# A change to a kernel

A Trainium2 kernel in raw Bass. Each change is traced through the code before it is run; then its result is given, and at the end why.

## The inputs

From the reference program:

~~~python
D_MODEL = 2048
BATCH = 1
SEQ = 256
DEPTH = 1
N_META = 16
CONV_W = D_MODEL // 2
N_CONV_GROUPS = 16
CONV_K = 3
RWKV_W = D_MODEL // 2
HEAD_N = 64
N_RWKV_HEADS = RWKV_W // HEAD_N
DECAY_LORA = 96
AAA_LORA = 96
GATE_LORA = 256
D_FF = 5632
FFN_K = 3
RMS_EPS = 1e-6
GN_EPS = 64e-5
DECAY_SCALE = math.exp(-0.5)
CONV_COLS = 3 * CONV_W
RWKV_COLS = 3 * RWKV_W + DECAY_LORA + AAA_LORA + GATE_LORA
IN_COLS = CONV_COLS + RWKV_COLS
N_MIXERS = 4
HEAD_DIM = 64
N_HEADS = D_MODEL // HEAD_DIM
N_KV_HEADS = N_HEADS // 4
GQA_GROUP = N_HEADS // N_KV_HEADS
WINDOW = 128
Q_BLOCK = 128
DIFF_HEADS = D_MODEL // (2 * HEAD_DIM)
DIFF_V_DIM = 2 * HEAD_DIM
HGRN_HEAD_DIM = 128
HGRN_HEADS = D_MODEL // HGRN_HEAD_DIM
HGRN_CHUNK = 64
IDX_HEADS = 16
IDX_DIM = 64
TOPK_MAX = 256
CONV_WIDTH = 3
NUM_BUCKETS = 32
MAX_DISTANCE = 128
N_SWA = len(range(0, DEPTH, N_MIXERS))
N_DIFF = len(range(1, DEPTH, N_MIXERS))
N_HGRN = len(range(2, DEPTH, N_MIXERS))
SWA_IN = sum(SWA_SPLITS)
def setup_inputs(seed=0):
    out = dict(first_inputs(seed))
    for name, value in second_inputs(seed + 1).items():
        if name != "x":
            out[name + "_2"] = value
    return out
def setup_inputs(seed=0):
    import zlib
    import numpy as np
    out = dict(_drawn_inputs(seed))
    spreads = {}
    factors = {'w_decay_up': 8.0, 'k_k': 7.489, 'ln_x_b': 3.223, 'swa_sinks_2': 5.346}
    for name, (base, spread) in spreads.items():
        noise = np.random.default_rng([zlib.crc32(name.encode()), seed]).standard_normal(out[name].shape)
        drawn = base * np.exp(spread * noise) if base else spread * noise
        out[name] = __import__('jax').numpy.asarray(drawn.astype(out[name].dtype))
    for name, factor in factors.items():
        out[name] = (out[name] * factor).astype(out[name].dtype)
    return out
~~~

## The kernel

This version passes the check below. Parts that the changes do not touch are left out, as marked.

~~~python
import math
from contextlib import ExitStack
import numpy as np
import concourse.bass as bass
from concourse import mybir
F32 = mybir.dt.float32
F32R = mybir.dt.float32r
ALU = mybir.AluOpType
ACT = mybir.ActivationFunctionType
P = 128
D = 2048
KT = D // P
# ... lines 13 to 18 left out
RT = RW // P
HEAD = 64
# ... lines 21 to 44 left out
                  ("a0", RT), ("k_k", RT), ("k_a", RT), ("r_k", RT), ("ln_w", RT), ("ln_b", RT),
                  ("conv_w", 3 * RT), ("conv_ffn", 3 * FT), ("conv_ffn2", 6 * FT)]:
    VEC[_name] = _n
    _n += _w
N_VEC = _n
C = 64
CHUNK_LENGTHS = [64, 64, 64, 64, 16]
# ... lines 52 to 58 stand in the diff
        SLOT[_c, _name] = len(SLOT)
# ... lines 60 to 66 stand in the diff
FILL, USED, ENDED = {}, {}, {}
_n = 0
for (_c, _name), _s in SLOT.items():
    _k = HALVES_OF[_c].get(_name, 0)
    FILL[_s] = range(_n, _n + _k)
    USED[_s] = [FIRST_FILL + x // 2 for x in range(_n, _n + _k) if x % 2]
    for _x in range(_n, _n + _k):
# ... lines 74 to 102 left out
def program(nc, d):
    with ExitStack() as ctx:
        def sem(name):
            return ctx.enter_context(nc.semaphore(name))
# ... lines 107 to 112 left out
        def persistent(name, shape, dt=F32):
            t = at(name, shape, dt, base[0])
            size = 4 * int(np.prod(shape[1:]))
# ... lines 116 to 138 left out
        def region(name, shape, offset, dt=F32):
            return at(name, shape, dt, R + offset)
# ... lines 141 to 147 left out
        ycl = region("ycl", [P, RT, LG], 91072, F32R)
        cum = region("cum", [P, RT, L], 99328)
        pe1 = region("pe1", [P, RT, C + 1], 108032)
        pinv = region("pinv", [P, RT, C], 110112)
        fac = [region("fac0", [P, RT, 2, C], 112160), region("fac1", [P, RT, 2, C], 116256)]
        bk = region("bk", [P, RT, 2, C], 120352)
        lmask = region("lmask", [P, 6, C], 124448)
# ... lines 155 to 161 stand in the diff
        sw = region("sw", [P, RT, L], 136128)
        reset = region("reset", [P, L], 144832)
        zd = region("zd", [P, 4, L], 147904)
        wdu = region("wdu", [LORA, RW], 152256)
        aup = region("aup", [LORA, RW], 156352)
        table = region("table", [32, N_HEADS], 82816)
        onehot = region("onehot", [32, 384], 160448)
# ... lines 169 to 171 left out
        def chunk_buffer(name):
            t = region(name, [P, RT, C], _o[0])
            _o[0] += 4 * RT * C
# ... lines 175 to 183 left out
        tt = at("tt", [P, RT, C], F32, LENT)
        tn = at("tn", [P, RT, C], F32, LENT + 4 * RT * C)
        qb = at("qb", [P, RT, C], F32, LENT + 8 * RT * C)
        zb = at("zb", [P, RT, C], F32, LENT + 12 * RT * C)
        st = region("st", [P, RT, C], 52224)
# ... lines 189 to 192 left out
        ysq = [region("ysq", [P, RT, C], 95200)] * 3 + [kt, bt]
# ... lines 194 to 221 left out
        for name, shape in (("sinks", [P, N_HEADS]), ("nsinks", [P, N_HEADS]), ("negmax", [P, 2, 2, 2]),
                            ("rowsum", [P, 2, 2, 2]), ("rdenom", [P, 2, 2, 2])):
            small.append(at(name, shape, F32, _o[0]))
            _o[0] += 4 * int(np.prod(shape[1:]))
        sinks, nsinks, negmax, rowsum, rdenom = small
        mix2 = region("mix2", [P, KT, SEQ], 52224)
        ps = ctx.enter_context(nc.psum_tensor("ps", [P, 8, 512], F32))
# ... lines 229 to 262 left out
        kt_ready, vb_ready, bt_ready, tn_ready, tt_ready = (sem("kt_ready"), sem("vb_ready"), sem("bt_ready"),
                                                            sem("tn_ready"), sem("tt_ready"))
        am_ready, q_done, q_ready, dn_done, dt_done = (sem("am_ready"), sem("q_done"), sem("q_ready"), sem("dn_done"),
                                                       sem("dt_done"))
        z_done, zb_ready, u_done, u_ready, s_done, st_ready, y_done, y_ready = (
            sem("z_done"), sem("zb_ready"), sem("u_done"), sem("u_ready"), sem("s_done"), sem("st_ready"),
# ... lines 269 to 276 stand in the diff
        nsinks_ready, sink_ready, s_ready, sc_ready, p_ready, sum_ready, pn_ready = (
            sem("nsinks_ready"), sem("sink_ready"), sem("s_ready"), sem("sc_ready"), sem("p_ready"), sem("sum_ready"),
            sem("pn_ready"))
        p_turned, pt_ready, o_done, o_high, o_low = (sem("p_turned"), sem("pt_ready"), sem("o_done"),
                                                     sem("o_high"), sem("o_low"))
        G0, n = {}, 0
# ... lines 283 to 294 left out
        OUTPUTS = ("w_out", "down", "out2")
# ... lines 296 to 314 left out
            return [(b, m * b, m) for b in range(parts)]
        root_column, inverse_column = root[:, 0:3], root[:, 4:7]
        XSPLIT = {"w_in": 0, "gate_up": 1, "in2": 2, "up2": 3}
        PAIRS = D_FF // 512
        OUT_PARTS = [(0, 0, 1024), (0, 1024, D), (1, 0, 1024), (1, 1024, 1536), (1, 1536, D)]
        N_RC = len(CHUNK_LENGTHS)
# ... lines 321 to 326 stand in the diff
            return sum(LEVELS[:c]) + l + 1
        def inner(c, l):
            return sum(LEVELS[:c]) - c + l
        def turned_level(c, l):
            return sum(LEVELS[:c]) - c + l + 1
        def not_last(c, l):
            return sum(LEVELS[:c]) - 2 * c + l
        def bank(b):
            return ps[:, b, :].rearrange("p (f t) -> p f t", f=RT)
        def halves(b):
            return ps[:, b:b + 2, 0:4 * C].rearrange("p b (f t) -> p b f t", f=4)
        def by_half(tiles):
            return tiles.rearrange("p (b f) t -> p b f t", b=2)
        def grams(b):
            return ps[:, b:b + 2, :].rearrange("p b (f x t) -> p (b f) x t", f=4, x=2)
        HEAD_ROWS = [slice(0, HEAD), slice(HEAD, P)]
        block = ctx.enter_context(nc.Block())
        @block.sync
        def _(sp):
            def tiles_in(j):
                sp.dma_start(h[:, 2 * j:2 * j + 2, :], d["ht"][:, 2 * j:2 * j + 2, :]).then_inc(h_landed[j], 16)
            constants = [(ones, "ones", consts), (table, "table", consts), (onehot, "onehot", consts),
                         (maskrow, "maskrow", consts), (ident, "ident", consts), (bones, "bones", consts),
                         (aup, "aup", lora_landed), (wdu, "wdu", lora_landed), (reset, "reset", lora_landed),
                         (lmask, "lmask", lora_landed), (gmask, "gmask", lora_landed), (identc, "identc", lora_landed),
                         (center, "center", lora_landed)]
# ... lines 353 to 389 left out
        def _(pool):
# ... lines 391 to 397 left out
            for s, (name, n) in enumerate(SUMS):
# ... lines 399 to 423 left out
                for c, m in enumerate(CHUNK_LENGTHS):
                    t0 = T0[c]
# ... lines 426 to 430 left out
                    if m < C:
# ... lines 432 to 439 left out
        def _(act):
            def high(n, slot):
# ... lines 442 to 448 left out
                act.activation(wh[:, slot], raw[:, slot], ACT.Copy).then_inc(high_ready, 1)
# ... lines 450 to 456 left out
            def square(src, index, n):
                if index >= 2:
                    act.wait_ge(sq_added, index - 1)
                act.activation(sq[:, index % 2, 0:n], src, ACT.Square).then_inc(sq_ready, 1)
            def take_root(name):
                act.wait_ge(ss_done, SUM[name] + 1)
                if name in OUTPUTS:
                    n = TOKENS[name]
                    b, _, m = token_parts(name)[-1]
                    act.activation(root_column[0:m, 0:b + 1], ps[0:m, 0:b + 1, 0], ACT.Sqrt, scale=1.0 / D,
# ... lines 467 to 469 left out
                    act.activation(rstd_post[:, 0:n], ps[:, 2, 0:n], ACT.Copy).then_inc(rstd_ready, 1)
                    return
                for b, col, t, n in sum_parts(name):
                    last = act.activation(root[:, t:t + n], ps[:, b, col:col + n], ACT.Sqrt, scale=1.0 / D, bias=eps[:, 0:1])
                last.then_inc(root_ready, 1)
            def x_tile(name, k, t0, gain):
                n = TOKENS[name]
                act.activation(x_halves(name)[0][:, k, 0:n], h[:, k, t0:t0 + n], ACT.Copy, scale=vcol(gain, k)).then_inc(x_high, 1)
                if FIRST[name]:
                    square(h[:, k, t0:t0 + n], SQ0[name] + k, n)
            def opening(name, tile):
                first = FIRST[name]
                for c in range(8):
# ... lines 483 to 485 left out
                    if c == 0 and first == 0:
                        act.wait_ge(half_landed, 16)
                        act.activation(wh[:, 0, 0], raw[:, 0, 0], ACT.Copy).then_inc(half_high, 1)
# ... lines 489 to 495 left out
                    if c == 0:
                        act.wait_ge(landed[0], 16)
                        act.activation(wh[:, 0, 1], raw[:, 0, 1], ACT.Copy).then_inc(high_ready, 1)
# ... lines 499 to 514 left out
            def mix_group(name, g, src, n):
                if g == 3:
                    x = OUTPUTS.index(name)
                    for k in range(4):
# ... lines 519 to 524 left out
                        else:
                            act.activation(sq_last[:, k - 2, 0:n], ps[:, 4 + k, 0:n], ACT.Square).then_inc(last_sq, 1)
                    return
                if name in WIDE:
                    b = 4 * (g % 2)
                    act.wait_ge(chunk_used, FIRST[name] + (g + 1) * CHUNKS[name])
                    act.activation(second[:], ps[:, b:b + 4, SEQ:2 * SEQ], ACT.Copy).then_inc(second_ready, 1)
# ... lines 532 to 535 left out
                for k in range(4 * g, 4 * g + 4):
                    act.activation(src[:, k, :], src[:, k, :], ACT.Copy, scale=vcol(POST_GAIN[name], k)).then_inc(gained, 1)
            def kept(name):
                return min(FIRST[name] + 4 * CHUNKS[name] + RING - 1, N_CHUNKS)
            def plain(name, evacuate, skipped=0, stops={}, ahead=0, late=0):
                first, per = FIRST[name], CHUNKS[name]
                for g in range(skipped, GROUPS[name]):
# ... lines 543 to 548 left out
                    if name in OUTPUTS and g == GROUPS[name] - 1:
                        count = min(count, per - 1)
                        act.activation(warmed[:, 2 + OUTPUTS.index(name):3 + OUTPUTS.index(name)], eps[:], ACT.Sqrt)
                    head = min(count, 1)
                    highs(start, head, start % RING)
                    if g and g - 1 not in stops:
                        evacuate(g - 1)
                    if count - head > 8:
                        more(start + head, count - head)
                    else:
                        highs(start + head, count - head, (start + head) % RING)
# ... lines 560 to 571 left out
            act.activation(warmed[:, 1:2], eps[:], ACT.Sqrt)
# ... lines 573 to 594 left out
            def lengths(half):
                act.wait_ge(pre_pe, 5 + half)
                act.activation(rkr[:, TILE_HALF[half]], ps[:, 4:8, 0:L], ACT.Sqrt).then_inc(pre_act, 1)
# ... lines 598 to 607 left out
            act.activation(rkr[:], kn[:], ACT.Square).then_inc(pre_act, 1)
# ... lines 609 to 614 left out
            def decays(c):
                n, t0 = CHUNK_LENGTHS[c], T0[c]
# ... lines 617 to 619 left out
                act.activation(pe1[:, :, 1:n + 1], cum[:, :, t0:t0 + n], ACT.Exp, scale=-DECAY_SCALE).then_inc(exp_ready, 1)
                act.activation(pinv[:, :, 0:n], cum[:, :, t0:t0 + n], ACT.Exp, scale=DECAY_SCALE).then_inc(exp_ready, 1)
# ... lines 622 to 624 left out
            highs(52, 8)
            def conv_high(half):
                act.wait_ge(yv_ready, half + 1)
                act.activation(ych[:, TILE_HALF[half]], bg[:], ACT.Copy).then_inc(y_high, 1)
            def refill(s):
                if ENDED.get(s - 2) == 9:
                    conv_high(0)
# ... lines 632 to 645 stand in the diff
                for f in range(4 * half, 4 * half + 4):
                    act.wait_ge(gate_done, f + 1)
                    act.activation(gate[:, f], ps[:, f % 4, 0:LG], ACT.Copy)
                    act.activation(gatew[:, f], ps[:, f % 4, 0:LG], ACT.Copy, scale=vcol("ln_w", f)).then_inc(gate_read, 1)
                    if f == 5:
                        conv_high(1)
            for c in range(N_RC):
                n, t0 = CHUNK_LENGTHS[c], T0[c]
                refill(SLOT[c, "gram"])
                act.wait_ge(vb_turned, c + 1)
                act.activation(vb[:], bank(4), ACT.Copy).then_inc(vb_ready, 1)
                if c < LAST:
                    act.wait_ge(b_turned, c + 1)
                    act.activation(bt[:], bank(5), ACT.Copy).then_inc(bt_ready, 1)
                refill(SLOT[c, "turn"])
                for l in range(1, LEVELS[c]):
                    act.wait_ge(q_done, inner(c, l))
                    act.activation(qb[:], bank(4), ACT.Copy).then_inc(q_ready, 1)
                    if l == 1 and c < LAST:
                        decays(c + 1)
                    if l == 2 and c < LAST:
                        act.wait_ge(k_turned, c + 1)
                        act.activation(kt[:], bank(5), ACT.Copy).then_inc(kt_ready, 1)
                    if l == 2 and c:
                        squares_of_y(c - 1)
# ... lines 671 to 674 left out
                        gates(1)
                    refill(SLOT[c, f"P{l}"])
                    if l == LEVELS[c] - 1:
                        act.wait_ge(z_done, c + 1)
                        act.activation(zb[:], bank(Z_BANK[c]), ACT.Copy).then_inc(zb_ready, 1)
                    refill(SLOT[c, f"J{l}"])
                act.wait_ge(u_done, c + 1)
# ... lines 682 to 687 stand in the diff
                    act.wait_ge(taps_done, 2)
# ... lines 689 to 696 stand in the diff
            act.activation(yrh[:, :, TA - TG:LG], yg[:, :, TA - TG:LG], ACT.Copy).then_inc(y_high, 1)
            act.dma_start(h[:], d["ht"]).then_inc(h_again, 16)
            plain("w_out", lambda g: mix_group("w_out", g, mix, LG), ahead=4, late=4)
            take_root("w_out")
            def residual_tile(name, k, t0, gain, base):
                act.wait_ge(h_ready, base + k + 1)
                x_tile(name, k, t0, gain)
            def feed_forward(name, block2):
# ... lines 705 to 711 left out
                def activated(p):
                    act.wait_ge(av_ready, p + P0 + 1)
                    act.activation(acth[:, bass.ds(p * 4, 4), :], av[:], ACT.Copy).then_inc(act_high, 1)
                def low_halves(p, half):
# ... lines 716 to 718 left out
                    act.activation(ups[half][:], ps[:, 4 * half:4 * half + 4, SEQ:2 * SEQ], ACT.Copy).then_inc(ups_ready, 1)
# ... lines 720 to 757 left out
            act.activation(vt[:, 0], ps[:, 4, :], ACT.Copy, scale=rstd_rows[:, 0:1])
            act.activation(vt[:, 1], ps[:, 5, :], ACT.Copy, scale=rstd_rows[:, 1:2]).then_inc(group_read, 1)
            highs(FIRST["in2"] + 22, 3, 2)
            highs(FIRST["in2"] + 25, 3, 1)
            def softmax_pair(i):
# ... lines 763 to 768 left out
                for e in range(2):
                    for b, cols in enumerate((slice(0, QB + 1), slice(QB + 1, SINKW))):
                        last = act.activation(pr[:, s, e, cols], sc[:, s, e, cols], ACT.Exp, scale=-1.0,
# ... lines 772 to 775 left out
            def turn_out(i):
# ... lines 777 to 779 left out
                act.activation(pt[:, i % 2].rearrange("p t q -> p (t q)"),
                               ps[:, 6:8, :].rearrange("p b n -> p (b n)")[:, 0:6 * QB], ACT.Copy).then_inc(pt_ready, 1)
            def out_high(i):
                act.wait_ge(o_done, i + 1)
                act.activation(y2h[:, i], ps[:, 7, SEQ:2 * SEQ], ACT.Copy).then_inc(o_high, 1)
# ... lines 785 to 804 left out
            def rows_of_h(t):
                act.wait_ge(h_turned, t + 1)
                act.activation(ht[:, t], ps[:, 4:8, :].rearrange("p b n -> p (b n)"), ACT.Copy).then_inc(ht_ready, 1)
            def square_rows(g, t):
                if g + t:
                    act.wait_ge(squared, 2 * g + t)
                act.activation(spent[:], ps[:, 2 * g + t, :], ACT.Square, accum_out=squares[:, t, g:g + 1]).then_inc(squared, 1)
            def squares_of_rows(g):
                if g < 3:
# ... lines 814 to 816 left out
                    if g == 2:
                        act.activation(warmed[:, 5:6], eps[:], ACT.Sqrt)
                    return
                act.wait_ge(partial_ready, 1)
                for t in range(2):
# ... lines 822 to 827 left out
                    act.activation(spread[:, t:t + 1], squares[:, t, 3:4], ACT.Sqrt, scale=1.0 / D,
# ... lines 829 to 834 left out
        def _(dve):
# ... lines 836 to 890 left out
            def plain(name, evacuate, skipped=0, stops={}, middles={}, ahead=0, late=0):
                first, per = FIRST[name], CHUNKS[name]
                for g in range(skipped, GROUPS[name]):
# ... lines 894 to 901 left out
                    head = min(count, 1)
                    lows(start, head, start % RING)
                    if g and g - 1 not in stops:
                        evacuate(g - 1)
                    if count - head > 8:
                        more(start + head, count - head)
                    elif g in middles:
                        lows(start + head, 3, (start + head) % RING)
                        middles[g]()
                        lows(start + head + 3, count - head - 3, (start + head + 3) % RING)
                    else:
                        lows(start + head, count - head, (start + head) % RING)
# ... lines 914 to 954 left out
            def keys():
                dve.wait_ge(z_ready, 3)
                for f in range(RT):
                    last = dve.tensor_scalar(kn[:, f], z[:, 4 + f, 1:L + 1], vcol("k_k", f), None, ALU.mult)
# ... lines 959 to 976 left out
            def inverse_lengths(c, half):
                n, t0 = CHUNK_LENGTHS[c], T0[c]
                part = rkr[:, TILE_HALF[half], t0:t0 + n]
                dve.wait_ge(pre_act, 9)
                dve.tensor_scalar(part, part, 1e-12, None, ALU.max).then_inc(dve_step, 1)
                dve.wait_ge(dve_step, steps.add())
                dve.reciprocal(part, part).then_inc(dve_step, 1)
                steps.add()
            def unit_keys(c):
                n, t0 = CHUNK_LENGTHS[c], T0[c]
                dve.wait_ge(dve_step, steps.n)
                dve.scalar_tensor_tensor(kn[:, :, t0:t0 + n], kn[:, :, t0:t0 + n], -1.0, rkr[:, :, t0:t0 + n], ALU.mult,
                                         ALU.mult).then_inc(dve_step, 1)
                dve.wait_ge(dve_step, steps.add())
                dve.scalar_tensor_tensor(b_[:, :, t0:t0 + n], kn[:, :, t0:t0 + n], -1.0, b_[:, :, t0:t0 + n], ALU.mult,
                                         ALU.mult).then_inc(keys_ready, 1)
            def factors(c):
                n, t0 = CHUNK_LENGTHS[c], T0[c]
# ... lines 995 to 997 left out
                if n < C:
                    dve.memset(dst[:, :, :, n:C], 0.0)
                dve.tensor_copy(pend[:, c], pe1[:, :, n])
                dve.tensor_tensor(dst[:, :, 0, 0:n], kn[:, :, t0:t0 + n], pe1[:, :, 0:n], ALU.mult)
# ... lines 1002 to 1034 left out
            inverse_lengths(0, 0)
            lows(46, 1, 2)
            inverse_lengths(0, 1)
            lows(47, 1, 3)
            unit_keys(0)
# ... lines 1040 to 1108 left out
            def refill(s, convolve=True):
                if convolve:
                    conv_rest(s)
                if s in ENDED:
                    return
                for n in (USED.get(s - 2, []) if s - 1 in ENDED else []) + USED.get(s - 1, []):
                    low(n + RING, n % RING)
# ... lines 1116 to 1119 left out
            def bonus_keys(c):
                now = slice(1 + T0[c], 1 + T0[c] + CHUNK_LENGTHS[c])
                zr = z[:, 12:20, now]
                r_k = vec[:, VEC["r_k"]:VEC["r_k"] + RT].unsqueeze(2).broadcast_to([P, RT, CHUNK_LENGTHS[c]])
# ... lines 1124 to 1126 left out
            def bonuses(c, b):
                n, now = CHUNK_LENGTHS[c], slice(1 + T0[c], 1 + T0[c] + CHUNK_LENGTHS[c])
                dve.wait_ge(bonus_done, c + 1)
                dve.tensor_tensor(z[:, 20:28, now], z[:, 20:28, now], bank(b)[:, :, 0:n], ALU.mult).then_inc(bonus_ready, 1)
            def inverse_spread(c, half):
                part = ysq[c][:, TILE_HALF[half], 0:CHUNK_LENGTHS[c]]
                dve.wait_ge(yroot_ready, c + 1)
                dve.reciprocal(part, part).then_inc(dve_step, 1)
                steps.add()
            def unit_y(c):
                n, t0 = CHUNK_LENGTHS[c], T0[c]
                dve.wait_ge(dve_step, steps.n)
                dve.tensor_tensor(kn[:, :, t0:t0 + n], kn[:, :, t0:t0 + n], ysq[c][:, :, 0:n], ALU.mult).then_inc(yn_ready, 1)
# ... lines 1140 to 1147 left out
            def gated(t0, t1, units):
                out = yg[:, :, t0 - TG:t1 - TG]
                dve.wait_ge(yn_ready, units)
                dve.tensor_tensor(out, kn[:, :, t0:t1], gatew[:, :, t0 - TG:t1 - TG], ALU.mult).then_inc(dve_step, 1)
                dve.wait_ge(dve_step, steps.add())
                dve.tensor_tensor(out, out, z[:, 20:28, 1 + t0:1 + t1], ALU.add).then_inc(yg_ready, 1)
            for c in range(N_RC):
                s = SLOT[c, "gram"]
# ... lines 1156 to 1172 left out
                refill(s)
                s = SLOT[c, "turn"]
                conv_read(s)
                dve.wait_ge(am_turned, c + 1)
                dve.tensor_tensor(tn[:], bank(7), over(identc[:], RT), ALU.add).then_inc(tn_ready, 1)
                dve.tensor_tensor(tt[:], bank(6), over(identc[:], RT), ALU.add).then_inc(tt_ready, 1)
# ... lines 1179 to 1182 left out
                refill(s)
                for l in range(1, LEVELS[c]):
                    s = SLOT[c, f"P{l}"]
# ... lines 1186 to 1190 left out
                    refill(s, False)
                    s = SLOT[c, f"J{l}"]
                    conv_read(s)
                    if l < LEVELS[c] - 1:
                        dve.wait_ge(dn_done, not_last(c, l))
                        dve.wait_ge(tn_ready, turned_level(c, l - 1))
                        dve.tensor_tensor(tn[:], tn[:], bank(5), ALU.add).then_inc(tn_ready, 1)
                    dve.wait_ge(dt_done, inner(c, l))
                    dve.wait_ge(tt_ready, level(c, l - 1))
                    dve.tensor_tensor(tt[:], tt[:], bank(6), ALU.add).then_inc(tt_ready, 1)
                    if c == LAST and l == 1:
                        bonuses(c, 4)
# ... lines 1203 to 1227 stand in the diff
                refill(s)
                s = SLOT[c, "output"]
                conv_read(s)
                if c < LAST:
                    dve.wait_ge(s_done, c + 1)
                    ends = pend[:, c].rearrange("p (b f) -> p b f", b=2).unsqueeze(3).broadcast_to([P, 2, 4, C])
                    if c:
                        dve.wait_ge(st_ready, c)
# ... lines 1236 to 1251 stand in the diff
            inverse_spread(LAST, 0)
            inverse_spread(LAST, 1)
            unit_y(LAST)
            gated(TA, L, N_RC)
            dve.wait_ge(yg_ready, 2)
            dve.wait_ge(y_high, 4)
            dve.tensor_tensor(yrl[:, :, TA - TG:LG], yg[:, :, TA - TG:LG], yrh[:, :, TA - TG:LG].bitcast(F32),
                              ALU.subtract).then_inc(y_low, 1)
            refill(s + 1)
# ... lines 1261 to 1407 left out
            def evacuate_in2(g):
                group_full("in2", g)
                r = over(rstd[:, 0:SEQ], 4)
                if g >= 2:
                    f = 4 * g - 8
                    dve.scalar_tensor_tensor(qf[:, f:f + 1, :], ps[:, 0:1, 0:SEQ], HEAD ** -0.5, over(rstd[:, 0:SEQ], 1),
                                             ALU.mult, ALU.mult).then_inc(q_first, 1)
                    ins = dve.scalar_tensor_tensor(qf[:, f + 1:f + 4, :], ps[:, 1:4, 0:SEQ], HEAD ** -0.5,
# ... lines 1416 to 1424 left out
            def head(i, e):
                return 4 * (2 * (i // 4) + e) + i % 4
            def scores(i):
# ... lines 1428 to 1431 left out
                for e in range(2):
                    rev = bias[:, head(i, e), ::-1]
                    sink = nsinks[:, head(i, e):head(i, e) + 1]
# ... lines 1435 to 1512 left out
        def _(pe):
# ... lines 1514 to 1538 left out
            def chunks_of(name, n0, slot0, parity, moving, n, rows, before=None, whole=True):
                per = CHUNKS[name]
                for c in rows:
                    if whole:
                        pe.wait_ge(low_ready, n0 + (c - rows[0] + 1))
                    slot = (slot0 + c - rows[0]) % RING
# ... lines 1545 to 1577 left out
            def square_sum(name):
                output = name in OUTPUTS
                if output:
                    pe.wait_ge(group_read, G0[name] + 3)
                if output:
                    x = OUTPUTS.index(name)
                    for k in range(2):
                        pe.wait_ge(last_sq, 2 * x + k + 1)
                        for b, t, m in token_parts(name):
                            pe.matmul(ps[0:m, b, 0:HEAD], sq_last[:, k, t:t + m], ones[:, 0:HEAD], start=(k == 0), stop=False)
                    pe.wait_ge(sq_added, SQ0[name] + SQUARES[name])
                    for b, t, m in token_parts(name):
                        last = pe.matmul(ps[0:m, b, 0:HEAD], sq_sum[:, t:t + m], ones[:, 0:HEAD], start=False, stop=True)
# ... lines 1591 to 1595 left out
                if output:
# ... lines 1597 to 1604 left out
            def whole(name, moving, halves, n, before):
# ... lines 1606 to 1610 left out
                last_group(name, halves, n)
# ... lines 1612 to 1642 left out
            def head_lengths(half):
                for i in range(4):
                    for rows in HEAD_ROWS:
                        last = pe.matmul(ps[rows, 4 + i, 0:L], bones[rows, rows], rkr[rows, 4 * half + i, :], start=True, stop=True)
# ... lines 1647 to 1698 left out
            def fill(s):
                for x in FILL[s]:
                    n, kk = FIRST_FILL + x // 2, x % 2
                    if x < 96:
                        g, k = 7 + x // 16, x % 16
                        if k == 0:
                            pe.wait_ge(front_read, g - 6)
                        (hi, lo), width = x_conv(k), LG + 2
                    else:
                        k = x - 96
                        if k == 0:
                            pe.wait_ge(gate_read, RT)
                            pe.wait_ge(y_low, 2)
                        (hi, lo), width = y_of(k), LG
                    if kk == 0:
                        pe.wait_ge(low_ready, n + 1)
                    for m in range(4):
                        if m == 2 and x < 96 and k == 0:
                            pe.wait_ge(group_read, g)
                        out = ps[:, m, 0:width]
                        w_high, w_low = wh[:, n % RING, kk, m * P:(m + 1) * P], wl[:, n % RING, kk, m * P:(m + 1) * P]
                        pe.matmul(out, w_high, hi, start=(k == 0), stop=False)
                        pe.matmul(out, w_high, lo, start=False, stop=False)
                        last = pe.matmul(out, w_low, hi, start=False, stop=(x < 96 and k == KT - 1))
                    if kk:
                        last.then_inc(chunk_used, 1)
            def head(b, f, lhs, rhs, crossed=False, start=True, stop=True, n=C, rows=C):
                for e in range(2):
                    o = 64 * (1 - e if crossed else e)
                    last = pe.matmul(ps[o:o + rows, b, C * f:C * f + n], lhs[HEAD_ROWS[e]], rhs[HEAD_ROWS[e]], start=start,
                                     stop=stop)
                return last
            def head_sum(b, f, c, lhs, rhs):
# ... lines 1732 to 1739 stand in the diff
                return head_sum(b, f, c, bones, z[:, 12 + f, 1 + T0[c]:1 + T0[c] + CHUNK_LENGTHS[c]])
            def gates(half):
                pe.wait_ge(gup_landed, 16)
                if not half:
                    pe.wait_ge(group_read, 13)
                for f in range(4 * half, 4 * half + 4):
# ... lines 1746 to 1751 left out
            def finish(c, name):
                if c == LAST and name in ("P2", "J2"):
                    gates(("P2", "J2").index(name))
                fill(SLOT[c, name])
            for c in range(N_RC):
                n, t0 = CHUNK_LENGTHS[c], T0[c]
# ... lines 1758 to 1760 left out
                if c:
                    pe.wait_ge(y_ready, c)
                else:
                    pe.wait_ge(group_read, 6)
                for part in (1, 0):
                    if c and part == 0:
                        pe.wait_ge(st_ready, c)
                    for f in (0, 4, 1, 5, 2, 6, 3, 7):
                        for e in range(2):
                            rows = HEAD_ROWS[1 - e if (f < 4) == (part == 1) else e]
                            last = pe.matmul(ps[rows, 4 + 2 * part + f // 4, P * (f % 4):P * (f % 4 + 1)],
                                             bk[HEAD_ROWS[e], f, part], now[HEAD_ROWS[e], f].rearrange("p x t -> p (x t)"),
                                             start=True, stop=True)
                    last.then_inc(gram_done, 1)
                finish(c, "gram")
                def turn_b(f):
                    return head(5, f, bk[:, f, 0], identc, f >= 4)
# ... lines 1778 to 1784 stand in the diff
                    for f in range(RT):
                        head(7, f, am[0][:, f], identc)
                        last = head(6, f, identc, am[0][:, f], True)
                    last.then_inc(am_turned, 1)
                if c == 0:
                    matrix_turned()
# ... lines 1791 to 1807 left out
                finish(c, "turn")
                for l in range(1, LEVELS[c]):
                    final = l == LEVELS[c] - 1
                    def product(f):
                        return head(4, f, am[l % 2][:, f], tn[:, f], True)
                    def z_chunk(f):
                        return head(Z_BANK[c], f, gak[:, f], vb[:, f], start=(f == 0), stop=(c == 0 and f == RT - 1))
                    def z_state(f):
                        return head(Z_BANK[c], f, now[:, f, 0], st[:, f], f < 4, start=False, stop=(f == 3))
# ... lines 1817 to 1829 left out
                    elif l == 2:
                        if c:
                            pe.wait_ge(bonus_ready, c if c < LAST else N_RC)
                        for f in range(4):
                            product(f)
                            if c < LAST:
                                k_last = turn_k(4 + f)
                        if c < LAST:
# ... lines 1838 to 1864 stand in the diff
                        if c == LAST:
                            for f in range(RT):
                                z_chunk(f)
                            for f in range(4, RT):
                                z_last = z_state(f)
                            z_last.then_inc(z_half, 1)
                    elif l == 4:
                        if c:
                            pe.wait_ge(yroot_ready, c)
# ... lines 1874 to 1896 left out
                    for f in range(RT):
                        last = head(6, f, qb[:, f], tt[:, f])
                        if not final:
                            n_last = head(5, f, tt[:, f], qb[:, f], True)
# ... lines 1901 to 1907 left out
                    if c == LAST and l == 1:
                        pe.wait_ge(bonus_keys_ready, N_RC)
# ... lines 1910 to 1913 left out
                def half_head(b, f, lhs, rhs, crossed, start, stop, n):
                    for e in range(2):
                        rows = HEAD_ROWS[1 - e if crossed else e]
                        last = pe.matmul(ps[rows, b + f // 4, C * (f % 4):C * (f % 4) + n], lhs[HEAD_ROWS[e]], rhs[HEAD_ROWS[e]],
# ... lines 1918 to 1925 left out
                def state_keys(f):
                    return half_head(4, f, kt[:, f], vb[:, f], f < 4, f % 4 == 0, False, C)
                def state_update(f):
                    return half_head(4, f, bt[:, f], ub[:, f], f >= 4, False, f % 4 == 3, C)
                pe.wait_ge(tt_ready, level(c, LEVELS[c] - 1))
                pe.wait_ge(zb_ready, c + 1)
                if c == LAST:
                    pe.wait_ge(yroot_ready, c)
                for f in range(RT):
                    last = head(5, f, tt[:, f], zb[:, f], True)
# ... lines 1936 to 1940 left out
                finish(c, "update")
# ... lines 1942 to 1948 left out
                if c < LAST:
                    for f in range(4):
                        state_keys(4 + f)
                        s_last = state_keys(f)
                    s_last.then_inc(state_half, 1)
# ... lines 1954 to 1956 left out
                    o_last = out_update(4 + f)
                o_last.then_inc(y_done, 1)
                if c < LAST:
                    pe.wait_ge(state_half, c + 1)
                    for f in range(4):
                        state_update(f)
# ... lines 1963 to 1976 stand in the diff
            pe.wait_ge(bonus_ready, N_RC)
            chunks_of("w_out", FIRST["w_out"] + 4, 0, 1, y_of, LG, range(0, 4))
            pe.wait_ge(y_low, 4)
            chunks_of("w_out", FIRST["w_out"] + 8, 0, 0, y_of, LG, range(4, 8))
            chunks_of("w_out", FIRST["w_out"] + 12, 0, 1, y_of, LG, range(4, 8))
            pe.wait_ge(group_read, G0["w_out"] + 1)
# ... lines 1983 to 2057 left out
            def scores(i):
# ... lines 2059 to 2065 left out
                for b, (q0, cols) in enumerate(((0, slice(0, QB)), (QB, slice(QB, 384)))):
                    for e in range(2):
                        rows = HEAD_ROWS[e]
                        last = pe.matmul(ps[:, 4 + e, cols], qf[rows, i, q0:q0 + QB], kf[rows, g2, 0:QB + q0], start=True, stop=True)
                last.then_inc(s_ready, 1)
            def turn(i):
# ... lines 2072 to 2090 left out
            for i in range(N_PAIRS + 2):
# ... lines 2092 to 2099 left out
                if 1 <= i <= N_PAIRS:
                    turn(i - 1)
# ... lines 2102 to 2150 left out
def _features(v):
    return np.asarray(v).reshape(-1, P).T
def _chunks(w):
    rows, cols = w.shape
    w = w.reshape(rows // 256, 2, P, cols // 512, 512)
    return np.ascontiguousarray(w.transpose(3, 0, 2, 1, 4)).reshape(-1, P, 2, 512)
def _pad(w, axis, n):
    widths = [(0, 0)] * w.ndim
    widths[axis] = (0, n)
    return np.pad(w, widths)
def _lora_parts(v, axis):
    a, b, c = np.split(v, [LORA, 2 * LORA], axis=axis)
    return [_pad(a, axis, P - LORA), _pad(b, axis, P - LORA), c]
def _constants():
    i = np.arange(P)
    same_head = (i[:, None] // C == i[None, :] // C).astype(np.float32)
    src, dst = i[:, None] % C, i[None, :] % C
    lsrc, ldst = i[:, None] % C, np.arange(C)[None, :]
    lmask = np.stack([(lsrc // (2 * m) == ldst // (2 * m)) * (lsrc % (2 * m) < m) * (ldst % (2 * m) >= m)
                      for m in (1, 2, 4, 8, 16, 32)], axis=1)
# ... lines 2171 to 2177 stand in the diff
    ok = (dist >= 0) & (dist < QB)
    near = np.maximum(dist, 0)
    far = np.log(np.maximum(near, 1).astype(np.float32) / np.float32(16)) / np.float32(math.log(8.0))
    bucket = np.where(near < 16, near, np.minimum(16 + (far * 16).astype(np.int32), 31))
    onehot = (np.arange(32)[:, None] == bucket[None, :]) & ok[None, :]
    maskrow = np.broadcast_to(np.where(ok, 0.0, MASKED), (32, 384))
    return {"ident": np.eye(P), "ones": np.ones((P, P)), "bones": same_head, "lmask": lmask, "gmask": gmask,
            "identc": identc, "center": center, "reset": reset, "onehot": onehot, "maskrow": maskrow}
_OUT = (P, 2, D)
def kernel(**inputs):
    import concourse.bacc as bacc
    from concourse.bass_utils import run_bass_kernel_spmd
    a = {k: np.asarray(v) for k, v in inputs.items()}
    hidden = np.concatenate([a["meta_tokens"], a["x"][0]], axis=0)
    conv, rwkv = a["w_in"][:, :3 * RW], a["w_in"][:, 3 * RW:]
    gate_b, gate_c, hx = np.split(conv, 3, axis=1)
    order = np.r_[RW:2 * RW, 0:RW, 2 * RW:3 * RW]
# ... lines 2195 to 2198 left out
    gate, up = np.split(a["w_gate_up"], 2, axis=1)
    gate_up = np.stack([gate.reshape(D, -1, 512), up.reshape(D, -1, 512)], axis=2).reshape(D, -1)
    up2 = a["ffn_w_up_2"][0].reshape(D, 2, -1, 512).transpose(0, 2, 1, 3).reshape(D, -1)
    heads = a["swa_w_in_2"][0][:, :D].reshape(D, 4, 2, 4, HEAD).transpose(0, 1, 3, 2, 4).reshape(D, D)
    in2 = np.concatenate([a["swa_w_in_2"][0][:, D:], heads], axis=1)
    out2 = a["swa_w_out_2"][0].reshape(4, 2, 4, HEAD, D).transpose(0, 2, 1, 3, 4).reshape(D, D)
    mu = np.concatenate(_lora_parts(a["mu_rwkv"][3 * RW:], 0) + [a["mu_rwkv"][order]])
# ... lines 2206 to 2208 left out
    def opened(w):
        return np.concatenate([w[[8 * g + c for g, c in TWO]], w[16:]])
    w_out = _chunks(a["w_out"])
    w_out = w_out[np.r_[0:4, 8:12, 4:8, 12:32]]
    arrays = {
        "ht": hidden.T.reshape(KT, P, L).transpose(1, 0, 2),
        "w_in": _chunks(np.concatenate(columns, axis=1)), "w_out": w_out, "gate_up": opened(_chunks(gate_up)),
        "down": _chunks(a["w_down"]), "in2": opened(_chunks(in2)), "out2": _chunks(out2), "up2": opened(_chunks(up2)),
        "down2": _chunks(a["ffn_w_down_2"][0]),
        "vec": np.concatenate([_features(v) for v in vectors], axis=1),
        "wdu": a["w_decay_up"], "aup": a["a_up"], "gup": a["g_up"].reshape(2, P, RW).transpose(1, 0, 2),
        "gain": a["norm_g_2"][0][3:4], "table": a["rel_bias_table_2"], "sinks": np.broadcast_to(a["swa_sinks_2"][0], (P, N_HEADS)),
        **{k: np.asarray(v, np.float32) for k, v in _constants().items()},
# ... lines 2222 to 2224 left out
    for name, v in arrays.items():
        v = np.ascontiguousarray(v)
# ... lines 2227 to 2231 left out
    return np.ascontiguousarray(out.transpose(1, 0, 2).reshape(SEQ, D))[None]
~~~

## The check

Each version is built for the chip and then run in the instruction-level simulator with its race detector on. The run must end, and the outputs must be finite and agree with the reference within bounds. A version can fail by a data race, a semaphore race, a deadlock, NaN or inf, wrong values, a read of memory that it has not written, or a refusal by the build. The simulator fills memory that was never written with NaN and refuses most reads of bytes that still belong to an earlier tile.

## Change 1, to the kernel above

~~~diff
--- before.py
+++ after.py
@@ -52,7 +52,7 @@
 LEVELS = [6, 6, 6, 6, 4]
 SLOTS_OF = [["gram", "turn"] + [part + str(l) for l in range(1, LEVELS[c]) for part in "PJ"] + ["update", "output"]
             for c in range(len(CHUNK_LENGTHS))]
-SLOTS_OF[-1] += ["center", "var"]
+SLOTS_OF[-1] += ["var"]
 SLOT = {}
 for _c, _names in enumerate(SLOTS_OF):
     for _name in _names:
@@ -60,7 +60,7 @@
 HALVES = {"gram": 2, "turn": 2, "P1": 1, "J1": 2, "P2": 1, "J2": 2, "P3": 1, "J3": 2, "P4": 1, "J4": 2, "P5": 1,
           "J5": 2, "update": 2, "output": 1}
 THIRD_HALVES = {**HALVES, "update": 1, "output": 2}
-LAST_HALVES = {"gram": 2, "turn": 2, "P1": 2, "J1": 2, "J3": 2, "update": 2, "output": 1, "center": 1, "var": 2}
+LAST_HALVES = {"gram": 2, "turn": 2, "P1": 2, "J1": 2, "J3": 2, "update": 2, "output": 2, "var": 2}
 FIRST_HALVES = {**HALVES, "gram": 3, "turn": 1}
 HALVES_OF = [FIRST_HALVES, HALVES, THIRD_HALVES, HALVES, LAST_HALVES]
 FIRST_FILL = 7 * 8
@@ -155,7 +155,7 @@
         gmask = region("gmask", [P, 2, C], 125984)
         identc = region("identc", [P, C], 126496)
         pend = region("pend", [P, len(CHUNK_LENGTHS), RT], 126752)
-        center = region("center", [P, P], 126912)
+        center = region("center", [P, C], 126912)
         b_ = region("b", [P, RT, L], 0)
         kn = region("kn", [P, RT, L], 8704)
         rkr = region("rkr", [P, RT, L], 82816)
@@ -269,8 +269,7 @@
             sem("y_done"), sem("y_ready"))
         keys_ready, bonus_keys_ready, bonus_done, bonus_ready = (sem("keys_ready"), sem("bonus_keys_ready"),
                                                                  sem("bonus_done"), sem("bonus_ready"))
-        centered, ysq_ready, spread_done, yroot_ready = (sem("centered"), sem("ysq_ready"), sem("spread_done"),
-                                                         sem("yroot_ready"))
+        ysq_ready, spread_done, yroot_ready = sem("ysq_ready"), sem("spread_done"), sem("yroot_ready")
         yn_ready, yg_ready, gup_landed, taps_done = sem("yn_ready"), sem("yg_ready"), sem("gup_landed"), sem("taps_done")
         ups_ready = sem("ups_ready")
         rows_turned, rows_ready, q_first = sem("rows_turned"), sem("rows_ready"), sem("q_first")
@@ -321,6 +320,7 @@
         T0 = [sum(CHUNK_LENGTHS[:c]) for c in range(N_RC)]
         LAST = N_RC - 1
         Z_BANK = [7] * LAST + [5]
+        SPREAD_BANK = [7] * LAST + [5]
         TA = T0[LAST - 1]
         TILE_HALF = [slice(0, 4), slice(4, 8)]
         def level(c, l):
@@ -632,14 +632,13 @@
                 for n in USED[s]:
                     high(n + RING, n % RING)
             def squares_of_y(c):
-                n, t0, b = CHUNK_LENGTHS[c], T0[c], bank(7)
-                act.wait_ge(centered, c + 1)
-                act.activation(ysq[c][:, :, 0:n], b[:, :, 0:n], ACT.Square)
-                act.activation(kn[:, :, t0:t0 + n], b[:, :, 0:n], ACT.Copy).then_inc(ysq_ready, 1)
+                n, t0 = CHUNK_LENGTHS[c], T0[c]
+                act.wait_ge(y_ready, c + 1)
+                act.activation(ysq[c][:, :, 0:n], kn[:, :, t0:t0 + n], ACT.Square).then_inc(ysq_ready, 1)
             def spread_of_y(c):
                 n = CHUNK_LENGTHS[c]
                 act.wait_ge(spread_done, c + 1)
-                act.activation(ysq[c][:, :, 0:n], bank(7)[:, :, 0:n], ACT.Sqrt, scale=1.0 / HEAD,
+                act.activation(ysq[c][:, :, 0:n], bank(SPREAD_BANK[c])[:, :, 0:n], ACT.Sqrt, scale=1.0 / HEAD,
                                bias=gn_eps[:, 0:1]).then_inc(yroot_ready, 1)
             def gates(half):
                 act.wait_ge(bk_ready, 2 * N_RC)
@@ -682,6 +681,8 @@
                 act.activation(ub[:], bank(5), ACT.Copy).then_inc(u_ready, 1)
                 refill(SLOT[c, "update"])
                 act.wait_ge(y_done, c + 1)
+                if c == LAST:
+                    act.activation(by_half(ysq[c][:, :, 0:n]), halves(6)[:, :, :, 0:n], ACT.Square).then_inc(ysq_ready, 1)
                 act.activation(by_half(kn[:, :, t0:t0 + n]), halves(6)[:, :, :, 0:n], ACT.Copy).then_inc(y_ready, 1)
                 refill(SLOT[c, "output"])
                 if c == LAST - 1:
@@ -689,8 +690,6 @@
                     act.dma_start(gup[:], d["gup"]).then_inc(gup_landed, 16)
             act.wait_ge(yg_ready, 1)
             act.activation(yrh[:, :, 0:TA - TG], yg[:, :, 0:TA - TG], ACT.Copy).then_inc(y_high, 1)
-            squares_of_y(LAST)
-            refill(SLOT[LAST, "center"])
             spread_of_y(LAST)
             refill(SLOT[LAST, "var"])
             act.wait_ge(yg_ready, 2)
@@ -1203,25 +1202,29 @@
                     conv_rest(s - 1)
                     if c < 2 and l in (1, 2):
                         inverse_lengths(2 * c + 1, l - 1)
-                    if c < 2 and l in (4, 5):
-                        inverse_lengths(2 * c + 2, l - 4)
+                    if c == 0 and l == 5:
+                        inverse_lengths(2, 0)
+                    if c == 1 and l in (4, 5):
+                        inverse_lengths(4, l - 4)
                     if c < 2 and l == 3:
                         unit_keys(2 * c + 1)
                     if l == 3 and c < LAST:
                         factors(c + 1)
                     refill(s)
-                    if 0 < c < LAST and l in (4, 5):
-                        inverse_spread(c - 1, l - 4)
+                    if 0 < c < LAST and l == 5:
+                        inverse_spread(c - 1, 0)
                     if c == LAST and l == 2:
                         conv_low(1)
                     if c == LAST and l == 3:
                         inverse_spread(c - 1, 0)
                 s = SLOT[c, "update"]
                 conv_read(s)
-                if c < 2:
-                    unit_keys(2 * c + 2)
+                if c == 0:
+                    inverse_lengths(2, 1)
+                if c == 1:
+                    unit_keys(4)
                 if 0 < c < LAST:
-                    unit_y(c - 1)
+                    inverse_spread(c - 1, 1)
                 if c == LAST:
                     inverse_spread(c - 1, 1)
                     unit_y(c - 1)
@@ -1236,16 +1239,18 @@
                         dve.tensor_tensor(by_half(st[:]), by_half(st[:]), halves(4), ALU.add).then_inc(dve_step, 1)
                         dve.wait_ge(dve_step, steps.add())
                     dve.tensor_tensor(by_half(st[:]), by_half(st[:]) if c else halves(4), ends, ALU.mult).then_inc(st_ready, 1)
+                    if c == 0:
+                        unit_keys(2)
+                    else:
+                        unit_y(c - 1)
                 else:
                     gated_bonus(TG, TA, LAST - 1)
                     gated(TG, TA, LAST - 1)
                 refill(s)
-            s = SLOT[LAST, "center"]
             dve.wait_ge(yg_ready, 1)
             dve.wait_ge(y_high, 3)
             dve.tensor_tensor(yrl[:, :, 0:TA - TG], yg[:, :, 0:TA - TG], yrh[:, :, 0:TA - TG].bitcast(F32),
                               ALU.subtract).then_inc(y_low, 1)
-            refill(s)
             s = SLOT[LAST, "var"]
             gated_bonus(TA, L, N_RC)
             refill(s)
@@ -1732,8 +1737,6 @@
                 for rows in HEAD_ROWS:
                     last = pe.matmul(ps[rows, b, C * f:C * f + CHUNK_LENGTHS[c]], lhs[rows, rows], rhs[rows], start=True, stop=True)
                 return last
-            def center_of(b, c, f):
-                return head_sum(b, f, c, center, kn[:, f, T0[c]:T0[c] + CHUNK_LENGTHS[c]])
             def spread_of(b, c, f):
                 return head_sum(b, f, c, bones, ysq[c][:, f, 0:CHUNK_LENGTHS[c]])
             def bonus_of(b, c, f):
@@ -1778,7 +1781,7 @@
                 def turn_k(f):
                     return head(5, f, bk[:, f, 1], identc, f < 4)
                 def turn_v(f):
-                    return head(4, f, z[:, 20 + f, 1 + t0:1 + t0 + n], identc, f < 4, rows=n)
+                    return head(4, f, z[:, 20 + f, 1 + t0:1 + t0 + n], center, f < 4, rows=n)
                 def matrix_turned():
                     pe.wait_ge(k_masked, c + 1)
                     pe.wait_ge(am_ready, level(c, 0))
@@ -1838,27 +1841,19 @@
                             k_last.then_inc(k_half, 1)
                         for f in range(4):
                             last = product(4 + f)
-                            if c:
-                                c_last = center_of(7, c - 1, f)
                         last.then_inc(q_done, 1)
                         if c < LAST:
                             pe.wait_ge(k_half, c + 1)
-                        for f in range(4):
-                            if c < LAST:
+                            for f in range(4):
                                 k_last = turn_k(f)
-                            if c:
-                                c_last = center_of(7, c - 1, 4 + f)
-                        if c < LAST:
                             k_last.then_inc(k_turned, 1)
-                        if c:
-                            c_last.then_inc(centered, 1)
                     elif l == 3:
                         if c:
                             pe.wait_ge(ysq_ready, c)
                         for f in range(RT):
                             last = product(f)
                             if c:
-                                s_last = spread_of(7, c - 1, f)
+                                s_last = spread_of(SPREAD_BANK[c - 1], c - 1, f)
                         last.then_inc(q_done, 1)
                         if c:
                             s_last.then_inc(spread_done, 1)
@@ -1963,14 +1958,9 @@
                         s_last = state_update(4 + f)
                     s_last.then_inc(s_done, 1)
                 finish(c, "output")
-            pe.wait_ge(y_ready, N_RC)
-            for f in range(RT):
-                last = center_of(7, LAST, f)
-            last.then_inc(centered, 1)
-            fill(SLOT[LAST, "center"])
             pe.wait_ge(ysq_ready, N_RC)
             for f in range(RT):
-                last = spread_of(7, LAST, f)
+                last = spread_of(SPREAD_BANK[LAST], LAST, f)
             last.then_inc(spread_done, 1)
             fill(SLOT[LAST, "var"])
             pe.wait_ge(yroot_ready, N_RC)
@@ -2171,7 +2161,7 @@
     t = np.arange(C)[None, :]
     gmask = np.stack([(i[:, None] % C) < t, (i[:, None] % C) <= t], axis=1)
     identc = lsrc == ldst
-    center = np.eye(P) - same_head / HEAD
+    center = identc - 1.0 / HEAD
     reset = np.ones((P, L))
     reset[:, 0:L:C] = 0.0
     dist = np.arange(384) - (QB - 1)
~~~

### Trace

1. Hunks, in order.
 - Slot "center" of the last chunk is dropped. `LAST_HALVES` gives "output" 2 halves instead of 1.
 - SBUF `center` shrinks from [P,P] to [P,C] at 126912.
 - Semaphore `centered` goes; `SPREAD_BANK = [7,7,7,7,5]` arrives.
 - ACT: `squares_of_y` reads `kn` instead of bank 7, and no longer rewrites `kn`. `spread_of_y` reads the new bank. In the last chunk a Square from banks 6/7 into `ysq[4]` (= `bt`) precedes the `kn` copy.
 - DVE: `inverse_lengths(2,1)`, `unit_keys(2)`, `inverse_spread` and `unit_y(c-1)` move later. One `refill` goes.
 - PE: `center_of` is removed. `turn_v` multiplies by `center`. The last spread goes to bank 5.
 - Host: `center = identc - 1.0 / HEAD`.

2. Is centring v the same as centring y? `turn_v` forms out[t,j] = sum_i v[i,t]·(δij − 1/64) over one head's 64 rows. `vb` then feeds `z_chunk(gak, vb)` and `state_keys(kt, vb)`. `zb`, `ub` and `st` are linear in it, with the v channel as a free axis. The state starts from `halves(4)` at c=0, so nothing uncentred enters. Hence y has zero mean over its channels up to rounding. The bonus uses `z[:, 20:28]`, which stays raw, and it is added after the normalisation as before. The algebra holds.

3. Shapes. `identc = lsrc == ldst` is [128,64] bool. Minus a float it is a float array of [128,64], matching the [P,C] region. `head` takes lhs rows [64,n] and rhs `center[HEAD_ROWS[e]]` [64,64], giving n rows by 64 columns, as with `identc`. Both operands are F32 and start at partition 0 or 64. `center` is loaded under the shared `lora_landed`, beside `identc`, and the number of DMAs is unchanged. The wait itself is left out. With several DMAs sharing the semaphore, a wait that protects `identc` has to be for the full count, by the skill page on DMA, and that covers `center`.

4. Fill count. Chunks 0 to 3 have 22 halves each, so the last starts at x=88. Old sum: 2+2+2+2+2+2+1+1+2=16. New: eight entries of 2=16. New slots: gram 88,89; turn 90,91; P1 92,93; J1 94,95; J3 96,97; update 98,99; output 100,101; var 102,103. Chunk number 56+101//2=106 moves from "center" to "output"; 107 stays in "var".

5. Do both refill chains keep order? ACT does 105 in update, 106 in output, 107 in var. DVE lags one slot: `refill(output)` takes USED[update]=[105], `refill(var)` takes [106], `refill(s + 1)` takes [107]. None is lost or doubled.
 Could there be a cycle? ACT's `high` for 106+RING depends at most on PE's fill of output. That fill precedes `pe.wait_ge(ysq_ready, N_RC)` and needs `low_ready` 107, which comes from an earlier refill. DVE's `gated(TG, TA, LAST - 1)` needs `yn_ready` 3, and by then four units were issued. ACT then reaches `yg_ready` 1. No cycle.

6. Counts. `ysq_ready`: `squares_of_y(0..3)` in chunks 1..4 at l=2 gives 4, and the last chunk's Square gives 5=N_RC. `spread_done`: 4 at l=3 of chunks 1..4, then 5. `yroot_ready` follows them. `centered` was waited on only inside `squares_of_y`. At c=1, l=2 ACT waits `y_ready` 1, its own earlier copy, so the same-engine read after write of `kn` is guarded.

7. Is `ysq` overwritten too early? Entries 0..2 share 95200. `unit_y(0)` now stands in chunk 1's output. ACT writes `ysq[1]` at chunk 2, l=2, after `q_done` for that level. Some PE waits around those products are left out. The DVE adds to `tn` that they consume come after chunk 1's output in DVE order, and the skill page calls the VectorE queue strict FIFO. `ysq[3]`=`kt`: its last reader `state_keys` in chunk 3 precedes chunk 4's l=2 on PE. `ysq[4]`=`bt`: its last reader is `state_update` in chunk 3, while ACT writes after `y_done` 5.

8. Overlap with `ycl` (91072 to 99328, half 1 starting at 95200): `ysq[2]` is last read by `unit_y(2)` in chunk 3's output, and `conv_low(1)` is at c=LAST, l=2, behind DVE's wait for `am_turned` 5, which PE raises after its wait for DVE's `k_masked` 5, itself later than `unit_y(2)`. `rkr` ends at 82816+8704=91520, touching half 0. All `unit_keys` finish by chunk 1's update. ENDED value 9 means x=47, in chunk 2. Clear.

9. PSUM bank 7 at l=3: its first new writer is the spread. Earlier bank-7 data are the turned matrix, read for `tn`, and possibly a bonus. The wait `bonus_ready` at l=2 remains. After it, `yroot_ready, c` at l=4 protects the later z writes. Bank 5 at l=2 still has `k_half` between the crossed and uncrossed `turn_k`. Removing `center_of` takes no wait away from it.

10. Bank 5 in the last chunk. Its last content is u, read by ACT into `ub` before ACT reaches the Square that raises `ysq_ready` to 5. PE writes bank 5 only after that. ACT may still be copying banks 6/7 into `kn`, a different pair of banks, so there is no collision. Fills use banks 0..3. Later `w_out` work is behind `yroot_ready, N_RC`, raised by a Sqrt after that copy.

11. Does `unit_y(LAST)` read `kn` before ACT's copy ends? Nothing waits on `y_ready` 5. DVE waits `yroot_ready` 5, from a Sqrt issued after the copy on ACT, whose queue is strict FIFO. The printed code already publishes an unincremented ACT write by a later increment (`gate` before `gatew`), so this is the same kind of order.

12. DVE moves. Chunk 0: lengths(1,·) at l=1,2; `unit_keys(1)` at 3; lengths(2,0) at 5; (2,1) in update; `unit_keys(2)` in output. Chunk 1: lengths(3,·) at l=1,2; `unit_keys(3)` at 3; (4,·) at 4,5; `unit_keys(4)` in update. `keys_ready` order stays 0,1,2,3,4, and `factors(2)` comes at chunk 1, l=3, after `unit_keys(2)`. Each unit waits `dve_step, steps.n`. The `st` write raises `st_ready`, outside that count, and the add before it is counted by `steps.add()`. `inverse_spread(c-1,·)` waits `yroot_ready` c, raised well before l=5.

13. Weighing. No fault appeared. The riskiest new accesses are the bank-5 spread and the early Square into `bt`. The line `act.activation(ub[:], bank(5), ACT.Copy)` standing before the Square on ACT, with `pe.wait_ge(ysq_ready, N_RC)`, closes the first, and `act.wait_ge(y_done, c + 1)` before the Square closes the second. What remains is unseen lines and the detector's view of the uncovered `kn` copy. A pass is expected.

Verdict before the run: it passes the check (chance of passing: 87 in 100).

### Result

The version passed the check. It also gave the right result on a Trainium2 chip.

## Why change 1 passed

A near version failed with a data race:

~~~text
PsumBankConflict: PSUM bank conflict (core 0): PE WRITE(ps) and the earlier Activation READ(ps) both use PSUM bank 7, partitions 0-31, and nothing orders them: the earlier instruction is Activation instruction #259 and engine PE is only synchronized with Activation instructions through #258.
Prior Instruction I-1359 : ACT Activation out=[dt.float32@kn_set+256:[[2176, 128], [272, 8], [1, 16]]] in=[dt.float32@ps_set+3072:[[4096, 128], [512, 2], [64, 4], [1, 16]], 0, 1, 0] func=ActivationFunctionType.Copy  update:S[y_ready]++1
[cut]
~~~

From that version to this one:

~~~diff
--- before.py
+++ after.py
@@ -321,4 +321,5 @@
         LAST = N_RC - 1
         Z_BANK = [7] * LAST + [5]
+        SPREAD_BANK = [7] * LAST + [5]
         TA = T0[LAST - 1]
         TILE_HALF = [slice(0, 4), slice(4, 8)]
@@ -638,5 +639,5 @@
                 n = CHUNK_LENGTHS[c]
                 act.wait_ge(spread_done, c + 1)
-                act.activation(ysq[c][:, :, 0:n], bank(7)[:, :, 0:n], ACT.Sqrt, scale=1.0 / HEAD,
+                act.activation(ysq[c][:, :, 0:n], bank(SPREAD_BANK[c])[:, :, 0:n], ACT.Sqrt, scale=1.0 / HEAD,
                                bias=gn_eps[:, 0:1]).then_inc(yroot_ready, 1)
             def gates(half):
@@ -1853,5 +1854,5 @@
                             last = product(f)
                             if c:
-                                s_last = spread_of(7, c - 1, f)
+                                s_last = spread_of(SPREAD_BANK[c - 1], c - 1, f)
                         last.then_inc(q_done, 1)
                         if c:
@@ -1960,5 +1961,5 @@
             pe.wait_ge(ysq_ready, N_RC)
             for f in range(RT):
-                last = spread_of(7, LAST, f)
+                last = spread_of(SPREAD_BANK[LAST], LAST, f)
             last.then_inc(spread_done, 1)
             fill(SLOT[LAST, "var"])
~~~

The change breaks most easily at the last chunk's tail. ACT raises `ysq_ready` with a Square of `halves(6)`. It then reads the same banks 6 and 7 again in the Copy to `kn`, which raises `y_ready`. PE waits only `pe.wait_ge(ysq_ready, N_RC)` before the spread, so the Copy may still be reading bank 7. The line that keeps this right is `SPREAD_BANK = [7] * LAST + [5]`: the last spread goes to bank 5. That bank's last reader, the Copy into `ub`, stands before the Square on ACT's in-order queue.

The near version wrote that spread with `spread_of(7, LAST, f)`. Its message names Activation #259, a Copy with output at `kn_set` and `update:S[y_ready]++1`, and says that PE is synchronized only through #258, which is then the Square. The PE write is not named; it is likely the last spread. The rule comes from the message and the PSUM page alike: two engines on one bank and quadrant must be ordered.

For chunks 0 to 3 bank 7 stays, because `squares_of_y` reads `kn` in SBUF after `act.wait_ge(y_ready, c + 1)`. Centring v instead of y is exact algebra, since y is linear in v per channel and the bonus keeps the raw v.

The trace in hindsight. The forecast was right. Step 10 decided it: "ACT may still be copying banks 6/7" into `kn`, while the spread writes bank 5. That is the very overlap the near version failed on. The recount agrees: 88 halves precede the last chunk, its new entries are eight times 2 = 16, chunk 106 falls in "output" and 107 in "var", and `rkr` ends at 91520. Step 3 rested on the unseen wait for `lora_landed`, and step 7 partly on left-out waits around the products. Step 11 leaned partly on the `gate` before `gatew` precedent. The simulator pass settles these for the checker, including the `kn` copy published by the later `yroot_ready`. The correct chip result shows no harm in that run.

To carry over. When an engine reads a PSUM bank twice and signals after the first read, check that the waiting engine's next write goes to another bank, or waits for the second read. Then check the new bank's last reader against the same signal.
